# A change to a kernel

A Trainium2 kernel in raw Bass. Each change is traced through the code before it is run; then its result is given, and at the end why.

## The inputs

From the reference program:

~~~python
D_MODEL = 1024
BATCH = 1
SEQ = 256
DEPTH = 2
GRID_W = 64
Q_BLOCK = 128
EPS = 1e-6
MIN_FORGET = 1e-20
A_HEADS = 6
A_KV_HEADS = 2
A_GROUP = A_HEADS // A_KV_HEADS
A_HEAD_DIM = 64
A_AXIS_DIM = A_HEAD_DIM // 2
ROPE_THETA = 10000.0
A_WIDTH = A_HEADS * A_HEAD_DIM
A_KV_WIDTH = A_KV_HEADS * A_HEAD_DIM
B_HEADS = 4
B_HEAD_DIM = 48
B_V_DIM = 2 * B_HEAD_DIM
B_QK_WIDTH = B_HEADS * 2 * B_HEAD_DIM
B_WIDTH = B_HEADS * B_V_DIM
C_HEADS = 4
C_KEY_DIM = 64
C_VAL_DIM = 64
C_KEY_WIDTH = C_HEADS * C_KEY_DIM
C_VAL_WIDTH = C_HEADS * C_VAL_DIM
C_CHUNK = 16
D_MIX = A_WIDTH + B_WIDTH + C_VAL_WIDTH
IN_SPLITS = (A_WIDTH, A_KV_WIDTH, A_KV_WIDTH,
             B_QK_WIDTH, B_QK_WIDTH, B_WIDTH,
             C_KEY_WIDTH, C_KEY_WIDTH, C_KEY_WIDTH, C_VAL_WIDTH, C_VAL_WIDTH)
IN_COLS = A_WIDTH + 2 * A_KV_WIDTH + 2 * B_QK_WIDTH + B_WIDTH + 3 * C_KEY_WIDTH + 2 * C_VAL_WIDTH
D_FF = 2816
CONV_W = 3
MIX_WIDTH = D_MODEL
GROUP_WIDTH = MIX_WIDTH // 4
MIX_HEAD_DIM = 64
def setup_inputs(seed=0):
    out = dict(first_inputs(seed))
    for name, value in second_inputs(seed + 1).items():
        if name != "x":
            out[name + "_2"] = value
    return out
def setup_inputs(seed=0):
    import zlib
    import numpy as np
    out = dict(_drawn_inputs(seed))
    spreads = {}
    factors = {'a_q_norm': 8.0,
     'a_k_norm': 8.0,
     'b_q_norm': 3.301,
     'b_k_norm': 3.329,
     'b_sub_norm': 3.078,
     'c_out_norm': 4.299,
     'conv_b': 2.855,
     'mla_q_norm_2': 8.0,
     'mla_kv_norm_2': 7.128,
     'cf_dw_b_2': 4.908,
     'cf_ln_g_2': 7.369,
     'cf_ln_b_2': 7.287,
     'swa_sinks_2': 8.0,
     'mix_norm_g_2': 5.044}
    for name, (base, spread) in spreads.items():
        noise = np.random.default_rng([zlib.crc32(name.encode()), seed]).standard_normal(out[name].shape)
        drawn = base * np.exp(spread * noise) if base else spread * noise
        out[name] = __import__('jax').numpy.asarray(drawn.astype(out[name].dtype))
    for name, factor in factors.items():
        out[name] = (out[name] * factor).astype(out[name].dtype)
    return out
~~~

## The kernel

This version passes the check below. Parts that the changes do not touch are left out, as marked.

~~~python
import math
from contextlib import ExitStack
import numpy as np
import concourse.bass as bass
from concourse import mybir
from concourse.alu_op_type import AluOpType as ALU
F32 = mybir.dt.float32
F32R = mybir.dt.float32r
I32 = mybir.dt.int32
U32 = mybir.dt.uint32
ACT = mybir.ActivationFunctionType
AX = mybir.AxisListType
P = 128
SEQ = 256
TT = SEQ // P
D = 1024
DC = D // P
# ... lines 18 to 23 left out
A_HEADS, A_KV, A_DIM = 6, 2, 64
B_HEADS, B_DIM = 4, 48
B_V = 2 * B_DIM
C_HEADS, C_DIM = 4, 64
# ... lines 28 to 37 left out
M_QK = M_NOPE + M_ROPE
CF_K = 31
S_HEADS, S_KV, S_DIM, WINDOW = 4, 2, 64, 128
PH, NK, TOPK = 8, 128, 16
LEVELS = [1, 2, 4, 8, 16, 32, 64]
SLOTS = 4
class Chain:
    def __init__(self, sem):
        self.sem, self.n = sem, 0
# ... lines 47 to 50 left out
class Kernel:
    def __init__(self, nc, ctx, ins, out):
        self.nc, self.ctx, self.ins, self.out = nc, ctx, ins, out
        self.sems = {}
        self.x = self.sb("x", [P, TT, D], F32)
        self.hT_hi = self.sb("hT_hi", [P, DC, SEQ], F32R)
        self.hT_lo = self.sb("hT_lo", [P, DC, SEQ], F32R)
        self.raw = self.sb("w_raw", [P, SLOTS, D], F32)
        self.w_hi = self.sb("w_hi", [P, SLOTS, 512], F32R)
        self.w_lo = self.sb("w_lo", [P, SLOTS, 512], F32R)
        self.ident = self.sb("ident", [P, P], F32)
        self.iota = self.sb("iota", [P, NK], F32)
        self.sem_names = ([f"raw{i}_in" for i in range(SLOTS)] + ["w_hi_done", "w_lo_done", "w_used"])
        for n in self.sem_names:
            self.sem(n)
        self.restart()
    def sb(self, name, shape, dt, ctx=None):
        return (ctx or self.ctx).enter_context(self.nc.sbuf_tensor(name, shape, dt))
    def ps(self, name, shape, ctx):
        return ctx.enter_context(self.nc.psum_tensor(name, shape, F32))
    def sem(self, name):
        if name not in self.sems:
            self.sems[name] = self.ctx.enter_context(self.nc.semaphore(name))
        return self.sems[name]
    def restart(self):
        self.half = 0
        self.ahead = 0
# ... lines 78 to 89 left out
        for q, (src, width) in enumerate(pieces):
            self.load_piece(sp, self.half // 2 + q, src, width)
    def load_piece(self, sp, p, src, width=512, rep=0):
        if p >= SLOTS:
            sp.wait_ge(self.sem("w_lo_done"), 2 * (p - SLOTS + 1) + 2 * SLOTS * rep)
        dst = self.raw[:, p % SLOTS, 0:2 * width]
        sp.dma_start(dst, src).then_inc(self.sem(f"raw{p % SLOTS}_in"), 16)
# ... lines 97 to 110 left out
    def row_half(self, pe, k, c, banks, width=512, rep=0):
        pe.wait_ge(self.sem("w_lo_done"), k + 1 + 2 * SLOTS * rep)
        hi, lo = self.w_hi[:, k % SLOTS, 0:width], self.w_lo[:, k % SLOTS, 0:width]
        for t in range(TT):
            cols = slice(t * P, (t + 1) * P)
            self.nc.tensor.matmul(banks[t], self.hT_hi[:, c, cols], hi, start=(c == 0), stop=False)
            self.nc.tensor.matmul(banks[t], self.hT_hi[:, c, cols], lo, start=False, stop=False)
            last = self.nc.tensor.matmul(banks[t], self.hT_lo[:, c, cols], hi, start=False, stop=(c == DC - 1))
        last.then_inc(self.sem("w_used"), 1)
    def col_half(self, pe, k, bank, rep=0):
        pe.wait_ge(self.sem("w_lo_done"), k + 1 + 2 * SLOTS * rep)
        for j in range(4):
# ... lines 123 to 127 left out
            last = self.nc.tensor.matmul(bank, lo, self.hT_hi[:, c, :], start=False, stop=(c == DC - 1))
        last.then_inc(self.sem("w_used"), 1)
    def out_half(self, pe, k, act_hi, act_lo, acc, h, start, stop, rep=0):
        pe.wait_ge(self.sem("w_lo_done"), k + 1 + 2 * SLOTS * rep)
        hi, lo = self.w_hi[:, k % SLOTS, :], self.w_lo[:, k % SLOTS, :]
        for t in range(TT):
            cols = slice(t * P, (t + 1) * P)
# ... lines 135 to 137 left out
            last = self.nc.tensor.matmul(bank, act_lo[:, cols], hi, start=False, stop=stop)
        last.then_inc(self.sem("w_used"), 1)
# ... lines 140 to 143 left out
def bcast_mid(ap, n):
    v = ap.unsqueeze(len(ap.shape) - 1)
    return v.to_broadcast([*ap.shape[:-1], n, ap.shape[-1]])
def bcast_last(ap, n):
    return ap.unsqueeze(len(ap.shape)).to_broadcast([*ap.shape, n])
def rms_rows(K, src, dst, ctx, name, sync=None):
# ... lines 150 to 170 left out
def transpose_split(K, src, gain, ctx, name, sync=None):
    nc = K.nc
    ps = K.ps(f"{name}_ps", [P, DC, 512], ctx)
    turned, hi_done = K.sem(f"{name}_turned"), K.sem(f"{name}_hi_done")
    with nc.Block() as block:
# ... lines 176 to 185 left out
        def _(act):
            for c in range(DC):
                act.wait_ge(turned, c + 1)
                g = 1.0 if gain is None else gain[:, c:c + 1]
                nc.scalar.activation(K.hT_hi[:, c, :], ps[:, c, 0:SEQ], ACT.Copy,
                                     scale=g).then_inc(hi_done, 1)
# ... lines 192 to 202 left out
def project(K, ctx, name, blocks, rows_dst, tiles, cols_dst, after=(), also=None):
# ... lines 204 to 275 left out
    K.ahead = len(after)
def gated_loop(K, ctx, name, n_tiles, n_up, unroll, up_src, down_src, gate_dve, act_in, mult_by, acc):
# ... lines 278 to 285 left out
    up = K.ps(f"{name}_up", [P, 2, n_up, 512], ctx)
# ... lines 287 to 291 left out
    pre_done, gelu_done, act_done, hi_done, lo_done = (
        K.sem(f"{name}_{s}_done") for s in ("pre", "gelu", "act", "hi", "lo"))
# ... lines 294 to 303 left out
    with nc.Block() as block:
# ... lines 305 to 317 left out
        def _(act):
            def gelu(j, n):
# ... lines 320 to 324 left out
                nc.scalar.activation(ge[:, b, :], act_in(up, b), ACT.Gelu).then_inc(gelu_done, 1)
# ... lines 326 to 343 left out
        def _(dve):
# ... lines 345 to 348 left out
            def multiply(j, n):
                b = j % 2
                dve.wait_ge(gelu_done, j + 1 + unroll * n)
                nc.vector.tensor_tensor(ac[:, b, :], ge[:, b, :], mult_by(up, b, j + unroll * n),
                                        ALU.mult).then_inc(act_done, 1)
# ... lines 354 to 393 left out
    K.ahead = 0
def attention(K, ctx, name, groups, probs):
# ... lines 396 to 408 left out
    with nc.Block() as block:
# ... lines 410 to 445 left out
        def _(act):
            for g, gr in enumerate(groups):
# ... lines 448 to 450 left out
                src, scale = (s_ps, gr["scale"]) if gr["bias"] is None else (s_sb, 1.0)
# ... lines 452 to 465 left out
                    nc.vector.tensor_scalar(low[:, g, :], top[:, g, :], -gr["scale"], None,
                                            ALU.mult).then_inc(max_done, 1)
# ... lines 468 to 472 left out
                        ins = nc.vector.scalar_tensor_tensor(s_sb[:, g % 3, u, :], s_ps[:, g % 3, u, :], gr["scale"],
                                                             gr["bias"], ALU.mult, ALU.add)
                else:
                    ins = nc.vector.scalar_tensor_tensor(s_sb[:, g % 3], s_ps[:, g % 3], gr["scale"],
                                                         gr["bias"], ALU.mult, ALU.add)
# ... lines 478 to 508 left out
def turn_heads(K, ctx, name, sources, dst):
    nc = K.nc
    ps = K.ps(f"{name}_ps", [P, 4, 2, SEQ], ctx)
# ... lines 512 to 515 left out
    with nc.Block() as block:
# ... lines 517 to 533 left out
        def _(dve):
            for g in range(1, groups, 2):
                dve.wait_ge(turned, g + 1)
                m = min(2, n - 2 * g)
                nc.vector.tensor_copy(dst[0:d, 2 * g:2 * g + m, :], ps[0:d, g % 4, 0:m]).then_inc(out_odd, 1)
# ... lines 539 to 592 left out
def mixer_a(K, rows, gains, cos_sin, mix):
    nc = K.nc
    nh = A_HEADS + A_KV
    with ExitStack() as ctx:
# ... lines 597 to 615 left out
        for t in range(TT):
            for h in range(0, A_HEADS, 2):
                hs = (h, h + 1)
                groups.append(dict(
                    t=t, q=[T[:, i, t * P:(t + 1) * P] for i in hs],
                    k=[T[:, A_HEADS + i // (A_HEADS // A_KV), :] for i in hs],
                    scale=A_DIM ** -0.5, bias=None, sink=None, mix=None,
# ... lines 623 to 633 left out
def mixer_b(K, rows, c0, gains, g0, lam_rows, lconst, alibi, mix):
# ... lines 635 to 637 left out
    with ExitStack() as ctx:
# ... lines 639 to 665 left out
        with ExitStack() as c2:
# ... lines 667 to 670 left out
            for t in range(TT):
                for h in range(B_HEADS):
                    groups.append(dict(
                        t=t, q=[T[:, 2 * h + u, t * P:(t + 1) * P] for u in range(2)],
                        k=[T[:, 2 * B_HEADS + 2 * h + u, :] for u in range(2)],
                        scale=B_DIM ** -0.5, bias=alibi[:, t, h, :], sink=None, mix=nlam,
# ... lines 677 to 684 left out
def mixer_c(K, cols, rows, c0, gains, logits, lb_weights, masks, mix):
    nc = K.nc
    HT = C_HEADS * C_DIM // P
    with ExitStack() as ctx:
        sb = lambda n, s, d=F32: K.sb(n, s, d, ctx)
# ... lines 690 to 705 left out
        S = {n: K.sem(f"c_{n}") for n in ("lb1", "lb2", "sig", "f", "ln", "exp", "X", "upd", "prod", "copied", "out", "diag")}
# ... lines 707 to 709 left out
        with nc.Block() as block:
            @block.vector
            def _(dve):
                K.dve.link(dve, nc.vector.tensor_reduce(mx[:, 0:HT], lg, AX.X, ALU.max))
                nc.vector.tensor_tensor(v3(pr), lg, bcast_last(mx[:, 0:HT], L), ALU.subtract).then_inc(S["lb1"], 1)
# ... lines 715 to 735 left out
            def _(act):
                act.wait_ge(S["lb1"], 1)
                nc.scalar.activation(m2, pr, ACT.Exp).then_inc(S["lb2"], 1)
                nc.scalar.activation(E[:, 0].rearrange("p a h s -> p (a h s)"),
                                     cols[:, HT:3 * HT, :].rearrange("p a s -> p (a s)"), ACT.Sigmoid).then_inc(S["sig"], 1)
# ... lines 741 to 832 left out
        with ExitStack() as c2:
            o = K.ps("c_out", [P, TT, 512], c2)
            with nc.Block() as block:
                @block.tensor
                def _(pe):
                    for t in range(TT):
                        for h in range(C_HEADS):
                            v = lambda c: rows[:, c, c0 + h * C_DIM:c0 + (h + 1) * C_DIM]
                            dst = o[:, t, h * C_DIM:(h + 1) * C_DIM]
# ... lines 842 to 848 left out
        dst = mix[:, :, D - C_HEADS * C_DIM:D]
# ... lines 850 to 854 left out
def first_layer(K, l):
    nc, I = K.nc, K.ins
    with ExitStack() as ctx:
        cols = K.sb("p1_cols", [P, 104 + 4], F32, ctx)
        lconst = K.sb("p1_consts", [P, 4], F32, ctx)
        loads, cols_in = K.sem("small_in"), K.sem("cols_in")
        with ExitStack() as c1:
            gains = K.sb("p1_rows", [P, I["rows1"].shape[1]], F32, c1)
            rows = K.sb("row_products", [P, TT, ROW1_W], F32, c1)
            chans = K.sb("col_products", [P, COL1[1] // P, SEQ], F32, c1)
            cos_sin = K.sb("axial_cos_sin", [P, 2, TT, 256], F32, c1)
            alibi = K.sb("alibi", [P, TT, B_HEADS, SEQ], F32, c1)
            masks = K.sb("scan_masks", [P, 1 + len(LEVELS), P], U32, c1)
            mix = K.sb("mixed", [P, TT, D], F32, c1)
            blocks, c = [], 0
            for b, (_, w) in enumerate(ROW1):
                blocks.append((layer_row(I[f"w_in_r{b}"], l), w, c))
                c += w
            tiles = layer_row(I["w_in_c"], l)
# ... lines 874 to 877 left out
            def small(sp):
                sp.dma_start(cols[:], layer_row(I["cols1"], l)).then_inc(cols_in, 16)
                K.prefetch(sp, first_pieces(blocks, tiles))
                for dst, src in ((gains[:], layer_vec(I["rows1"], l).partition_broadcast(P)),
                                 (lconst[:], layer_vec(I["lconst"], l).partition_broadcast(P)),
                                 (cos_sin[:], I["cos_sin"]), (alibi[:], I["alibi"]), (masks[:], I["masks"])):
                    sp.dma_start(dst, src).then_inc(loads, 16)
                sp.wait_ge(cols_in, 16)
            with ExitStack() as c2:
                rms_rows(K, K.x, mix, c2, "norm1", small)
                K.ahead = SLOTS
                transpose_split(K, mix, cols[:, 0:DC], c2, "turn1")
            with ExitStack() as c2:
                project(K, c2, "in1", blocks, rows, tiles, chans, first_pieces(out_blocks, None), (loads, 5 * 16))
# ... lines 892 to 898 left out
            mixer_c(K, chans, rows, 1792, gains[:, gc:gl], cols[:, 104:108], lconst[:, 2:4], masks, mix)
# ... lines 900 to 907 left out
        with ExitStack() as c1:
            h = K.sb("ffn_in", [P, TT, D], F32, c1)
            with ExitStack() as c2:
                rms_rows(K, K.x, h, c2, "norm2")
                transpose_split(K, h, cols[:, DC:2 * DC], c2, "turn3")
        with ExitStack() as c1:
            acc = K.ps("ffn_acc", [P, TT, 2, 512], c1)
            cv = K.sb("ffn_conv", [P, 2, SEQ], F32, c1)
            taps = cols[:, 16:104].rearrange("p (i q) -> p i q", q=4)
            tap_done = [K.sem(f"ffn_tap{q}_done") for q in range(2)]
            def conv(dve, up, b, i, done):
                g = up[:, b, 0, 0:SEQ]
# ... lines 920 to 928 left out
            gated_loop(K, c1, "ffn", FT, 2, 4,
                       up_src, down_src,
                       conv, lambda up, b: cv[:, b, :], lambda up, b, i: up[:, b, 1, 0:SEQ], acc)
# ... lines 932 to 941 left out
def rotary_table(K, positions, inv_freq, table):
# ... lines 943 to 949 left out
    with ExitStack() as ctx:
# ... lines 951 to 955 left out
        with nc.Block() as block:
# ... lines 957 to 961 left out
            def _(dve):
                link = lambda ins: K.dve.link(dve, ins)
                V = nc.vector
                dve.wait_ge(loads, 32)
                link(V.tensor_copy(pos[:], pos_i[:]))
                for t in range(TT):
                    ins = V.tensor_scalar(ang[:, 1, t, :], inv[:], pos[:, t:t + 1], None, ALU.mult)
                link(ins)
                link(V.tensor_scalar(k[:, 0], ang[:, 1], 1.0 / (2 * math.pi), MAGIC, ALU.mult, ALU.add))
                link(V.tensor_scalar(k[:, 1], k[:, 0], MAGIC, None, ALU.subtract))
                link(V.scalar_tensor_tensor(r[:, 0], k[:, 1], -C1, ang[:, 1], ALU.mult, ALU.add))
                link(V.scalar_tensor_tensor(ang[:, 0], k[:, 1], -C2, r[:, 0], ALU.mult, ALU.add))
                link(V.scalar_tensor_tensor(r[:, 1], k[:, 1], -C3, ang[:, 0], ALU.mult, ALU.add))
                link(V.tensor_scalar(r[:, 0], r[:, 1], math.pi / 2, None, ALU.add))
                link(V.tensor_scalar(k[:, 0], r[:, 0], math.pi, -2 * math.pi, ALU.is_gt, ALU.mult))
                link(V.tensor_tensor(r[:, 0], r[:, 0], k[:, 0], ALU.add))
                V.tensor_scalar(r[:], r[:], EDGE, -EDGE, ALU.min, ALU.max).then_inc(ready, 1)
                dve.wait_ge(ready, 2)
                for c in range(2):
                    for h in range(M_HEADS):
                        V.tensor_copy(table[:, c].rearrange("p (t h) w -> p t h w", t=TT)[:, :, h, :], sc[:, c])
# ... lines 983 to 986 left out
def layer_norm(K, name, src, dst, gain, bias, width):
# ... lines 988 to 990 left out
    with ExitStack() as ctx:
# ... lines 992 to 995 left out
        with nc.Block() as block:
            @block.vector
            def _(dve):
# ... lines 999 to 1008 left out
                for t in range(TT):
                    ins = nc.vector.tensor_scalar(dst[:, t], src[:, t], mv[:, t, 0:1], rt[:, t:t + 1],
                                                  ALU.subtract, ALU.mult)
                K.dve.link(dve, ins)
                for t in range(TT):
                    ins = nc.vector.tensor_tensor(dst[:, t], dst[:, t], gain, ALU.mult)
                K.dve.link(dve, ins)
                for t in range(TT):
                    nc.vector.tensor_tensor(dst[:, t], dst[:, t], bias, ALU.add)
# ... lines 1018 to 1021 left out
def convolutions(K, chans, cols, mix, cf_gain, cf_bias):
    nc = K.nc
    sig, turned, done = K.sem("cf_sigmoid"), K.sem("conv_turned"), K.sem("conv_done")
    with ExitStack() as ctx:
# ... lines 1026 to 1029 left out
        with ExitStack() as c2:
            ps = K.ps("conv_ps", [P, TT, 4, P], c2)
            with nc.Block() as block:
# ... lines 1033 to 1036 left out
                def _(dve):
# ... lines 1038 to 1040 left out
                    tap = lambda c, j: (cols[:, 3 * c + j:3 * c + j + 1] if c < 2 else
                                        cols[:, 6 + CF_K * (c - 2) + j:7 + CF_K * (c - 2) + j])
                    width = lambda c: 3 if c < 2 else CF_K
                    for c in range(4):
                        b = 0.0 if c < 2 else cols[:, 6 + 2 * CF_K + c - 2:7 + 2 * CF_K + c - 2]
# ... lines 1046 to 1070 left out
def mixer_attention(K, rows, gains, table, mix, mb, wb, w_uq, w_ukv):
    nc = K.nc
    SW = M_QR + M_KVR + M_ROPE
    with ExitStack() as ctx:
# ... lines 1075 to 1077 left out
        with ExitStack() as c2:
# ... lines 1079 to 1094 left out
            with ExitStack() as c3:
                ps = K.ps("m_up", [P, 2, TT, 512], c3)
                with nc.Block() as block:
                    @block.tensor
                    def _(pe):
                        for t in range(TT):
                            cs = slice(t * P, (t + 1) * P)
# ... lines 1102 to 1121 left out
            with nc.Block() as block:
# ... lines 1123 to 1127 left out
                def _(dve):
                    for t in range(TT):
                        hs = slice(t * M_HEADS, (t + 1) * M_HEADS)
                        nc.vector.tensor_copy(k2[:, hs, 0:M_NOPE],
                                              kv[:, t, 0:M_HEADS * M_NOPE].rearrange("p (h e) -> p h e", h=M_HEADS))
                        nc.vector.tensor_copy(k2[:, hs, M_NOPE:M_QK],
                                              bcast_mid(kpe[:, t].rearrange("p s w -> p (s w)"), M_HEADS))
# ... lines 1135 to 1142 left out
        for t in range(TT):
            cs = slice(t * P, (t + 1) * P)
            for h in range(0, M_HEADS, 2):
                v = lambda i: (lambda c: kv[:, c, 256 + i * M_V:256 + (i + 1) * M_V])
                groups.append(dict(t=t, q=[TM[:, i, cs] for i in (h, h + 1)], k=[TM[:, M_HEADS + i, :] for i in (h, h + 1)],
                                   scale=M_QK ** -0.5, bias=mb[:, t, :], sink=None, mix=None,
                                   v=[v(i) for i in (h, h + 1)], out=[o[:, t, i * M_V:(i + 1) * M_V] for i in (h, h + 1)]))
            for j in range(S_KV):
# ... lines 1151 to 1153 left out
                groups.append(dict(t=t, q=[TS[:, i, cs] for i in hs], k=[TS[:, S_HEADS + j, :]] * 2,
                                   scale=S_DIM ** -0.5, bias=wb[:, t, 2 * j:2 * j + 2, :], sink=sinks[:, 2 * j:2 * j + 2],
                                   mix=None, v=[vs, vs], out=[o[:, t, 256 + i * S_DIM:256 + (i + 1) * S_DIM] for i in hs]))
        attention(K, ctx, "m_att", groups, sums)
        with nc.Block() as block:
            @block.vector
            def _(dve):
                for t in range(TT):
                    for half, c0 in enumerate((256, 768)):
                        r = sums[:, 4 * t + 2 * half:4 * t + 2 * half + 2, :].rearrange("p a b -> p (a b)")
                        nc.vector.tensor_tensor(mix[:, t, c0:c0 + 256].rearrange("p (h w) -> p h w", h=4),
                                                o[:, t, 256 * half:256 * half + 256].rearrange("p (h w) -> p h w", h=4),
                                                bcast_last(r, 64), ALU.mult)
HALF = NK // 2
BODY = 4
def passes(eng, body, peel_last=False):
    body(0)
    with eng.Fori(1, HALF // BODY - peel_last) as n:
        body(n)
    if peel_last:
        body(HALF // BODY - 1)
def is_first(n):
    return isinstance(n, int) and n == 0
def tile_of(buf, i, part=slice(None)):
    if isinstance(i, int):
# ... lines 1179 to 1187 stand in the diff
        self.ahead = K.ahead
    def take_banks(self, ctx):
        self.up = self.K.ps(f"{self.name}_up", [P, 2, 512], ctx)
    def sync(self, sp):
        K, k0 = self.K, self.k0
        def body(n):
            for j in range(self.ahead if is_first(n) else 0, BODY):
                K.load_piece(sp, k0 // 2 + j, self.src(BODY * n + j), rep=n)
        passes(sp, body)
        for q, (src, width) in enumerate(self.next):
            K.load_piece(sp, k0 // 2 + HALF + q, src, width)
    def scalar(self, act):
        K, k0 = self.K, self.k0
# ... lines 1201 to 1208 stand in the diff
                    K.split_hi(act, k0 + 2 * j + h, rep=n)
                if j > 0 or not is_first(n):
                    gelu(j - 1, n)
        passes(act, body)
        gelu(BODY - 1, rounds - 1)
    def tensor_tile(self, pe, j, n):
        if j >= 2 or not is_first(n):
            pe.wait_ge(self.gelu_done, j - 1 + BODY * n)
        for h in range(2):
# ... lines 1218 to 1223 stand in the diff
class DownPhase:
    def __init__(self, K, ctx, name, act_buf, src, next_pieces, acc, bufs, start, stop):
        self.K, self.act_buf, self.src, self.next, self.acc = K, act_buf, src, next_pieces, acc
        self.hi, self.lo = bufs
        self.k0, self.start, self.stop = K.half, start, stop
        self.hi_done, self.lo_done = K.sem(f"{name}_hi_done"), K.sem(f"{name}_lo_done")
        self.ahead = K.ahead
    sync = UpPhase.sync
    split_lo = UpPhase.split_lo
    end = UpPhase.end
    def scalar(self, act):
        K, k0 = self.K, self.k0
        def body(n):
            for j in range(BODY):
                if j >= 2 or not is_first(n):
                    act.wait_ge(K.sem("w_used"), k0 + 2 * j - 2 + 2 * SLOTS * n)
                K.nc.scalar.activation(self.hi[:, j % 2, :], tile_of(self.act_buf, j + BODY * n),
                                       ACT.Copy).then_inc(self.hi_done, 1)
                for h in range(2):
                    K.split_hi(act, k0 + 2 * j + h, rep=n)
        passes(act, body)
    def act_lo(self, dve, j, n):
        dve.wait_ge(self.hi_done, j + 1 + BODY * n)
        self.K.nc.vector.tensor_tensor(self.lo[:, j % 2, :], tile_of(self.act_buf, j + BODY * n),
                                       self.hi[:, j % 2, :].bitcast(F32), ALU.subtract).then_inc(self.lo_done, 1)
    def tensor_tile(self, pe, j, n):
        pe.wait_ge(self.lo_done, j + 1 + BODY * n)
        last = isinstance(n, int) and n == HALF // BODY - 1 and j == BODY - 1
        for h in range(2):
            self.K.out_half(pe, self.k0 + 2 * j + h, self.hi[:, j % 2, :], self.lo[:, j % 2, :], self.acc, h,
# ... lines 1254 to 1286 stand in the diff
        ins.then_inc(self.multiplied, 1)
    def multiply(self, dve, b, n):
# ... lines 1289 to 1314 stand in the diff
    with K.nc.Block() as block:
        @block.sync
        def _(sp):
            phase.sync(sp)
        @block.scalar
        def _(act):
            phase.scalar(act)
# ... lines 1322 to 1328 stand in the diff
                for j in range(BODY):
                    if down:
                        phase.act_lo(dve, j, n)
# ... lines 1332 to 1340 stand in the diff
            def body(n):
                for j in range(BODY):
                    if gates:
                        gates.tensor(pe, j, n)
# ... lines 1345 to 1351 stand in the diff
    HP = 2 * PH
    NEG_MAX = -3.0e38
    HK = PH * TOPK
    V = nc.vector
    with ExitStack() as ctx:
        sb = lambda n, s, d=F32: K.sb(n, s, d, ctx)
        sc = sb("key_scores", [P, TT, HP, NK])
        top = sb("top_scores", [P, TT, HP, TOPK])
        topi = sb("top_index", [P, TT, HP, TOPK], U32)
        topf = sb("top_index_f", [P, TT, HP, TOPK])
        best = sb("best_scores", [P, TT, PH, TOPK])
        bj = sb("best_index", [P, TT, PH, TOPK], U32)
        part = sb("best_part", [P, TT, 2, HK], U32)
        partf = sb("best_part_f", [P, TT, 2, HK])
        res = sb("chosen_rows", [P, TT, 3, HK])
        sm = sb("gate_sums", [P, TT, PH])
        loads, exp_done = K.sem("keys_in"), K.sem("gate_exp")
        scored, copied = K.sem("keys_scored"), K.sem("keys_copied")
        with ExitStack() as c2:
            keys = K.sb("sub_keys", [P, HP, NK], F32, c2)
            ps = K.ps("key_scores_ps", [P, TT, HP // 4, 4, NK], c2)
# ... lines 1373 to 1391 left out
        K.half_filled = 0
        def fill(dve):
            if K.half_filled < 2 * HALF:
                K.split_lo(dve, phase.k0 + K.half_filled)
# ... lines 1396 to 1401 left out
        with ExitStack() as c2:
            phase.take_banks(c2)
            rest = K.sb("scores_rest", [P, 2, NK], F32, c2)
# ... lines 1405 to 1407 left out
            with nc.Block() as block:
                @block.sync
                def _(sp):
                    phase.sync(sp)
                @block.tensor
                def _(pe):
                    passes(pe, lambda n: [phase.tensor_tile(pe, j, n) for j in range(BODY)])
                def top16(dve, jobs):
                    for src, spare, v, i in jobs:
                        ins = V.max(v[:, 0:8], src)
                    link(dve, ins)
                    for src, spare, v, i in jobs:
                        V.max_index(i[:, 0:8], v[:, 0:8], src)
                        ins = V.match_replace(spare, v[:, 0:8], src, NEG_MAX)
                    link(dve, ins)
                    for src, spare, v, i in jobs:
                        ins = V.max(v[:, 8:16], spare)
                    link(dve, ins)
                    for src, spare, v, i in jobs:
                        ins = V.max_index(i[:, 8:16], v[:, 8:16], spare)
                    return ins
                @block.vector
                def _(dve):
# ... lines 1431 to 1434 left out
                    K.dve.link(dve, V.tensor_copy(topf[:], topi[:]))
                    for t in range(TT):
                        tv = top[:, t].rearrange("p (h a) k -> p h a k", a=2)
                        for h in range(0, PH, 2):
                            for u in range(2):
                                ins = V.tensor_tensor(cand[:, u].rearrange("p (a b) -> p a b", a=TOPK),
                                                      bcast_last(tv[:, h + u, 0, :], TOPK),
                                                      bcast_mid(tv[:, h + u, 1, :], TOPK), ALU.add)
# ... lines 1443 to 1445 left out
                    for t in range(TT):
                        ins = V.tensor_tensor(res[:, t, 2, :].rearrange("p (h k) -> p h k", h=PH), best[:, t],
                                              bcast_last(best[:, t, :, 0], TOPK), ALU.subtract)
                    ins.then_inc(exp_done, 1)
                    for t in range(TT):
                        flat = bj[:, t].rearrange("p h k -> p (h k)")
                        V.tensor_scalar(part[:, t, 0, :], flat, 4, None, ALU.logical_shift_right)
                        ins = V.tensor_scalar(part[:, t, 1, :], flat, 15, None, ALU.bitwise_and)
                    link(dve, ins)
                    link(dve, V.tensor_copy(partf[:], part[:]))
                    for t in range(TT):
                        tf = topf[:, t].rearrange("p (h a) k -> p h a k", a=2)
                        for a in range(2):
                            link(dve, V.tensor_tensor(eq[:], bcast_last(partf[:, t, a, :], TOPK),
                                                      bcast_mid(iota16, HK), ALU.is_equal))
                            for h in range(PH):
                                e = eq[:, h * TOPK:(h + 1) * TOPK, :]
                                ins = V.tensor_tensor(e, e, bcast_mid(tf[:, h, a, :], TOPK), ALU.mult)
# ... lines 1464 to 1466 left out
                            link(dve, V.tensor_reduce(res[:, t, a, :], eq[:], AX.X, ALU.add))
                    while K.half_filled < 2 * HALF:
# ... lines 1469 to 1471 left out
                    for t in range(TT):
                        ins = V.tensor_reduce(sm[:, t, :], g4(t), AX.X, ALU.add)
                    link(dve, ins)
                    link(dve, V.reciprocal(sm[:], sm[:]))
                    for t in range(TT):
                        V.tensor_tensor(g4(t), g4(t), bcast_last(sm[:, t, :], TOPK), ALU.mult)
                @block.scalar
                def _(act):
                    phase.scalar(act)
                    act.wait_ge(exp_done, 1)
                    nc.scalar.activation(res[:, :, 2, :], res[:, :, 2, :], ACT.Exp).then_inc(exp_done, 1)
            phase.end()
        with ExitStack() as c2:
            turn_heads(K, c2, "chosen", [(lambda t, j=j: res[:, t, j, :]) for j in range(3)], chosen)
def second_layer(K, l, table):
    nc, I = K.nc, K.ins
# ... lines 1488 to 1493 left out
    u_src = lambda i0: (lambda i: piece(I["peer_u_c"], l, NK, i + i0))
    v_src = lambda i0: (lambda i: piece(I["peer_v"], l, NK, i + i0))
    ahead = lambda src: [(src(i), 512) for i in range(SLOTS)]
    with ExitStack() as c1:
        gains = K.sb("p2_rows", [P, I["rows2"].shape[1]], F32, c1)
        cols = K.sb("p2_cols", [P, I["cols2"].shape[2]], F32, c1)
        rows = K.sb("row_products2", [P, TT, ROW2_W], F32, c1)
        mix = K.sb("mixed2", [P, TT, D], F32, c1)
        mixn = K.sb("mixed2_normed", [P, TT, D], F32, c1)
        causal = K.sb("causal", [P, TT, SEQ], F32, c1)
        window = K.sb("window", [P, TT, S_HEADS, SEQ], F32, c1)
        w_uq = K.sb("m_w_uq", [P, 2, M_HEADS * M_QK], F32, c1)
        w_ukv = K.sb("m_w_ukv", [P, 512], F32, c1)
        with ExitStack() as c2:
            chans = K.sb("col_products2", [P, 10, SEQ], F32, c2)
            with ExitStack() as c3:
                def small(sp):
                    K.prefetch(sp, first_pieces(in_blocks, in_tiles))
                    for dst, src in ((cols[:], layer_row(I["cols2"], l)),
# ... lines 1513 to 1515 left out
                        sp.dma_start(dst, src).then_inc(loads, 16)
                transpose_split(K, K.x, None, c3, "turn4", small)
            K.ahead = SLOTS
# ... lines 1519 to 1521 left out
            convolutions(K, chans, cols, mix, gains[:, GA:GA + 256], gains[:, GA + 256:GA + 512])
# ... lines 1523 to 1528 left out
            project(K, c2, "out2", out_blocks, mix, None, None, first_pieces([], q_tiles))
        with nc.Block() as block:
            @block.vector
            def _(dve):
                nc.vector.scalar_tensor_tensor(mixn[:], K.x[:], ALPHA, mix[:], ALU.mult, ALU.add)
        g1 = GA + 512 + D
        layer_norm(K, "ln1", mixn, K.x, gains[:, g1:g1 + D], gains[:, g1 + D:g1 + 2 * D], D)
    with ExitStack() as c1:
        chosen = K.sb("chosen", [P, 3, SEQ], F32, c1)
        act = [K.sb("expert_act0", [P, HALF, SEQ], F32, c1)]
        with ExitStack() as c2:
            transpose_split(K, K.x, None, c2, "turn6")
        with ExitStack() as c2:
            qT = K.sb("peer_qT", [P, 2 * PH, SEQ], F32, c2)
            with ExitStack() as c3:
                project(K, c3, "peer_q", [], None, q_tiles, qT, ahead(u_src(0)))
# ... lines 1545 to 1561 stand in the diff
                @block.vector
                def _(dve):
                    xv = K.x[:].rearrange("p t (h n) -> p t h n", h=2)
                    for t in range(TT):
                        nc.vector.scalar_tensor_tensor(xv[:, t], xv[:, t], ALPHA, acc[:, t], ALU.mult, ALU.add)
    with ExitStack() as c2:
        ln2 = K.sb("ln2_rows", [P, 2 * D], F32, c2)
        with nc.Block() as block:
            @block.sync
            def _(sp):
                sp.dma_start(ln2[:], layer_vec(I["ln2_rows"], l).partition_broadcast(P)).then_inc(late, 16)
                sp.wait_ge(late, 16)
        layer_norm(K, "ln2", K.x, K.x, ln2[:, 0:D], ln2[:, D:2 * D], D)
    K.clear()
def constants():
    f = np.float32
# ... lines 1578 to 1599 left out
    return {
        "causal": by_token(causal)[:, :, 0],
        "window": by_token(window),
        "iota": np.broadcast_to(np.arange(NK, dtype=f), (P, NK)),
# ... lines 1604 to 1618 left out
def layouts(a):
# ... lines 1620 to 1628 left out
    for b, (c0, w) in enumerate(ROW1):
# ... lines 1630 to 1641 left out
    for i, (c0, w) in enumerate(ROW2):
# ... lines 1643 to 1648 left out
    out["sub_keys"] = b["peer_sub_keys"].reshape(L, 2 * PH, NK, P).transpose(0, 3, 1, 2)
    out["peer_u_c"] = b["peer_u"].reshape(L, NK, NK, DC, P).transpose(0, 1, 4, 3, 2).reshape(L * NK, P, D)
    out["peer_v"] = b["peer_v"].reshape(L * NK, P, D)
    out["positions"] = b["positions"].reshape(TT, P).T
    return out
def build(nc, ins, out, layers=(True, True)):
    with ExitStack() as ctx:
        K = Kernel(nc, ctx, ins, out)
        first = K.sem("first_in")
        with nc.Block() as block:
            @block.sync
            def _(sp):
                sp.dma_start(K.x[:], ins["x"].rearrange("b (t p) d -> p (b t) d", p=P)).then_inc(first, 16)
                sp.dma_start(K.ident[:], ins["ident"]).then_inc(first, 16)
                sp.dma_start(K.iota[:], ins["iota"]).then_inc(first, 16)
# ... lines 1664 to 1686 left out
    arrays, ins = {}, {}
    for name, a in laid.items():
        arrays[f"in_{name}"] = np.ascontiguousarray(a)
        ins[name] = nc.dram_tensor(f"in_{name}", a.shape, mybir.dt.from_np(a.dtype), kind="ExternalInput").ap()
# ... lines 1691 to 1694 left out
~~~

## The check

Each version is built for the chip and then run in the instruction-level simulator with its race detector on. The run must end, and the outputs must be finite and agree with the reference within bounds. A version can fail by a data race, a semaphore race, a deadlock, NaN or inf, wrong values, a read of memory that it has not written, or a refusal by the build. The simulator fills memory that was never written with NaN and refuses most reads of bytes that still belong to an earlier tile.

## Change 1, to the kernel above

~~~diff
--- before.py
+++ after.py
@@ -1179,9 +1179,10 @@
         return buf[:, i, part]
     return buf[:, bass.ds(i, 1), part].rearrange("p a s -> p (a s)")
 class UpPhase:
-    def __init__(self, K, ctx, name, act_buf, src, next_pieces):
-        self.K, self.act_buf, self.src, self.next = K, act_buf, src, next_pieces
+    def __init__(self, K, ctx, name, act_buf, src, next_pieces, spare=None):
+        self.K, self.act_buf, self.src, self.next, self.spare = K, act_buf, src, next_pieces, spare
         self.k0, self.name = K.half, name
+        self.scaled = K.sem(f"{name}_scaled")
         if ctx is not None:
             self.take_banks(ctx)
         self.gelu_done = K.sem(f"{name}_gelu_done")
@@ -1201,8 +1202,13 @@
         rounds = HALF // BODY
         def gelu(j, n):
             act.wait_ge(K.sem("w_used"), k0 + 2 * j + 2 + 2 * SLOTS * n)
-            K.nc.scalar.activation(tile_of(self.act_buf, j + BODY * n), self.up[:, j % 2, 0:SEQ],
-                                   ACT.Gelu).then_inc(self.gelu_done, 1)
+            if self.spare is None:
+                dst = tile_of(self.act_buf, j + BODY * n)
+            else:
+                dst = self.spare[:, j % 2, :]
+                if j >= 2 or not is_first(n):
+                    act.wait_ge(self.scaled, j - 1 + BODY * n)
+            K.nc.scalar.activation(dst, self.up[:, j % 2, 0:SEQ], ACT.Gelu).then_inc(self.gelu_done, 1)
         def body(n):
             for j in range(BODY):
                 for h in range(2):
@@ -1218,6 +1224,10 @@
             self.K.col_half(pe, self.k0 + 2 * j + h, self.up[:, j % 2, 0:SEQ], rep=n)
     def split_lo(self, dve, j, h, n):
         self.K.split_lo(dve, self.k0 + 2 * j + h, rep=n)
+    def scale(self, dve, j, n):
+        dve.wait_ge(self.gelu_done, j + 1 + BODY * n)
+        a = tile_of(self.act_buf, j + BODY * n)
+        self.K.nc.vector.tensor_tensor(a, a, self.spare[:, j % 2, :], ALU.mult).then_inc(self.scaled, 1)
     def end(self):
         self.K.half += 2 * HALF
         self.K.ahead = len(self.next)
@@ -1254,33 +1264,35 @@
                             start=(self.start and is_first(n) and j == 0), stop=self.stop and last, rep=n)
 class GatePhase:
     TOK = 8
-    def __init__(self, K, name, act_buf, i0, iota, chosen, bufs, ps):
-        self.K, self.act_buf, self.i0, self.iota, self.chosen = K, act_buf, i0, iota, chosen
+    def __init__(self, K, name, acts, iota, chosen, bufs, ps):
+        self.K, self.acts, self.iota, self.chosen = K, acts, iota, chosen
         self.one, self.wgt, self.ps = *bufs, ps
-        self.eq_done, self.weighed, self.made, self.multiplied, self.moved = (
-            K.sem(f"{name}_{s}") for s in ("eq_done", "weighed", "made", "multiplied", "moved"))
+        self.eq_done, self.weighed, self.made, self.multiplied, self.moved, self.ones = (
+            K.sem(f"{name}_{s}") for s in ("eq_done", "weighed", "made", "multiplied", "moved", "ones"))
     def picks(self, j, b, n):
         t = self.TOK
         if isinstance(n, int):
             return self.chosen[:, j, 2 * t * n + t * b:2 * t * n + t * (b + 1)]
         return self.chosen[:, j, bass.ds(n * (2 * t) + t * b, t)]
+    def fill_ones(self, pool, tiles):
+        self.K.nc.gpsimd.memset(self.acts[1][:, tiles, :], 1.0).then_inc(self.ones, 1)
     def first_keys(self, dve, b, n):
         V = self.K.nc.vector
-        V.tensor_tensor(self.wgt[:, b], bcast_last(self.picks(0, b, n), HALF),
-                        bcast_mid(self.iota[:, self.i0:self.i0 + HALF], self.TOK), ALU.is_equal).then_inc(self.eq_done, 1)
+        V.tensor_tensor(self.wgt[:, b], bcast_last(self.picks(0, b, n), NK),
+                        bcast_mid(self.iota, self.TOK), ALU.is_equal).then_inc(self.eq_done, 1)
     def weigh(self, pool, b, n):
         pool.wait_ge(self.eq_done, b + 1 + 2 * n)
-        self.K.nc.gpsimd.tensor_tensor(self.wgt[:, b], self.wgt[:, b], bcast_last(self.picks(2, b, n), HALF),
+        self.K.nc.gpsimd.tensor_tensor(self.wgt[:, b], self.wgt[:, b], bcast_last(self.picks(2, b, n), NK),
                                        ALU.mult).then_inc(self.weighed, 1)
     def second_keys(self, dve, b, n):
         V = self.K.nc.vector
         V.tensor_tensor(self.one[:, b], bcast_last(self.picks(1, b, n), NK),
                         bcast_mid(self.iota, self.TOK), ALU.is_equal).then_inc(self.made, 1)
-    def tensor_bank(self, pe, b, n):
+    def group(self, pe, b, n):
         pe.wait_ge(self.made, b + 1 + 2 * n)
         pe.wait_ge(self.weighed, b + 1 + 2 * n)
-        if b or not is_first(n):
-            pe.wait_ge(self.moved, 2 * n - 1 + 2 * b)
+        if not is_first(n):
+            pe.wait_ge(self.moved, 2 * n - 1 + b)
         for u in range(self.TOK):
             ins = self.K.nc.tensor.matmul(self.ps[:, b, u, :], self.one[:, b, u, :], self.wgt[:, b, u, :],
                                           start=True, stop=True)
@@ -1289,26 +1301,42 @@
         dve.wait_ge(self.multiplied, b + 1 + 2 * n)
         t = self.TOK
         cols = (slice(2 * t * n + t * b, 2 * t * n + t * (b + 1)) if isinstance(n, int) else bass.ds(n * (2 * t) + t * b, t))
-        a = self.act_buf[:, :, cols].rearrange("p i t -> p t i")
-        self.K.nc.vector.tensor_tensor(a, a, self.ps[:, b], ALU.mult).then_inc(self.moved, 1)
-    def vector(self, dve, j, n, after):
+        for half, buf in enumerate(self.acts):
+            a = buf[:, :, cols].rearrange("p i t -> p t i")
+            ins = self.K.nc.vector.tensor_tensor(a, a, self.ps[:, b, :, half * HALF:(half + 1) * HALF], ALU.mult)
+        ins.then_inc(self.moved, 1)
+    def vector(self, dve, phase, j, n, after):
+        if after == 1 and (j > 0 or not is_first(n)):
+            if is_first(n) and j == 1:
+                dve.wait_ge(self.ones, 1)
+            phase.scale(dve, *((j - 1, n) if j else (BODY - 1, n - 1)))
         if (j, after) == (0, 0):
             self.first_keys(dve, 0, n)
-        elif (j, after) == (0, 1):
+        elif (j, after) == (1, 0):
             self.second_keys(dve, 0, n)
         elif (j, after) == (1, 1) and not is_first(n):
             self.multiply(dve, 1, n - 1)
         elif (j, after) == (2, 0):
             self.first_keys(dve, 1, n)
-        elif (j, after) == (2, 1):
+        elif (j, after) == (3, 0):
             self.second_keys(dve, 1, n)
         elif (j, after) == (3, 1):
+            if is_first(n):
+                dve.wait_ge(self.ones, 2)
             self.multiply(dve, 0, n)
     def tensor(self, pe, j, n):
         if j == 1 and not is_first(n):
-            self.tensor_bank(pe, 1, n - 1)
+            self.group(pe, 1, n - 1)
         elif j == 3:
-            self.tensor_bank(pe, 0, n)
+            self.group(pe, 0, n)
+    def gpsimd(self, pool):
+        def body(n):
+            self.weigh(pool, 0, n)
+            if is_first(n):
+                self.fill_ones(pool, slice(BODY, HALF))
+            self.weigh(pool, 1, n)
+        self.fill_ones(pool, slice(0, BODY))
+        passes(pool, body)
 def peer_phase(K, phase, gates):
     last = HALF // BODY - 1
     down = isinstance(phase, DownPhase)
@@ -1322,7 +1350,7 @@
         if gates:
             @block.gpsimd
             def _(pool):
-                passes(pool, lambda n: [gates.weigh(pool, b, n) for b in range(2)])
+                gates.gpsimd(pool)
         @block.vector
         def _(dve):
             def body(n):
@@ -1332,9 +1360,10 @@
                     for h in range(2):
                         phase.split_lo(dve, j, h, n)
                         if gates:
-                            gates.vector(dve, j, n, h)
+                            gates.vector(dve, phase, j, n, h)
             passes(dve, body)
             if gates:
+                phase.scale(dve, BODY - 1, last)
                 gates.multiply(dve, 1, last)
         @block.tensor
         def _(pe):
@@ -1345,7 +1374,7 @@
                     phase.tensor_tile(pe, j, n)
             passes(pe, body, peel_last=down and phase.stop)
             if gates:
-                gates.tensor_bank(pe, 1, last)
+                gates.group(pe, 1, last)
     phase.end()
 def choose_experts(K, l, qT, iota16, chosen, phase):
     nc, I = K.nc, K.ins
@@ -1545,17 +1574,18 @@
             up = UpPhase(K, None, "up0", act[0], u_src(0), ahead(u_src(HALF)))
             choose_experts(K, l, qT, K.iota[:, 0:TOPK], chosen, up)
         act.append(K.sb("expert_act1", [P, HALF, SEQ], F32, c1))
-        one = K.sb("onehot_second", [P, 2, GatePhase.TOK, NK], F32, c1)
-        wgt = K.sb("onehot_first_gated", [P, 2, GatePhase.TOK, HALF], F32, c1)
-        gps = K.ps("gates_ps", [P, 2, GatePhase.TOK, HALF], c1)
         with ExitStack() as c2:
-            up = UpPhase(K, c2, "up1", act[1], u_src(HALF), ahead(v_src(0)))
-            peer_phase(K, up, GatePhase(K, "gate0", act[0], 0, K.iota[:], chosen, (one, wgt), gps))
+            one = K.sb("onehot_second", [P, 2, GatePhase.TOK, NK], F32, c2)
+            wgt = K.sb("onehot_first_gated", [P, 2, GatePhase.TOK, NK], F32, c2)
+            gelu = K.sb("expert_gelu", [P, 2, SEQ], F32, c2)
+            gps = K.ps("gates_ps", [P, 2, GatePhase.TOK, NK], c2)
+            up = UpPhase(K, c2, "up1", act[1], u_src(HALF), ahead(v_src(0)), gelu)
+            peer_phase(K, up, GatePhase(K, "gates", act, K.iota[:], chosen, (one, wgt), gps))
         with ExitStack() as c2:
             acc = K.ps("peer_acc", [P, TT, 2, 512], c2)
             bufs = [K.sb(f"expert_{x}", [P, 2, SEQ], F32R, c2) for x in ("hi", "lo")]
             down = DownPhase(K, c2, "down0", act[0], v_src(0), ahead(v_src(HALF)), acc, bufs, True, False)
-            peer_phase(K, down, GatePhase(K, "gate1", act[1], HALF, K.iota[:], chosen, (one, wgt), gps))
+            peer_phase(K, down, None)
             down = DownPhase(K, c2, "down1", act[1], v_src(HALF), [], acc, bufs, False, True)
             peer_phase(K, down, None)
             with nc.Block() as block:
~~~

### Trace

1. The hunks in order.
 - UpPhase constructor: a `spare` argument and a semaphore `{name}_scaled`.
 - `gelu`: with a spare, writes `spare[:, j % 2, :]` and waits `scaled`.
 - `scale`: a new VectorE product on `act_buf` tile j+4n.
 - GatePhase: takes both `acts`, adds `ones`, widens `wgt` from 64 to 128 columns, changes the `moved` wait.
 - `multiply`: two VectorE products, one on each act buffer, one `moved` increment.
 - `vector`: `second_keys` moves earlier, `scale` is added at `after == 1`, and there are waits on `ones`.
 - `gpsimd`: two memsets of act1 around `weigh`.
 - `peer_phase`: a final `scale`; both down phases lose their gates.
 - `second_layer`: `one`, `wgt`, `gelu` and `gps` move into the scope of up1.

2. PSUM. `gps` is 2·8·128·4 = 8192 bytes, four banks; each b has two. `up` is 2·512·4 = 4096 bytes, two banks. The total is six of eight. Each matmul output is 512 bytes and lies in one bank. Each is `start=True, stop=True` and nothing accumulates across them, so clearing the bank's written-bits does no harm. `acc` comes after that scope closes and takes four banks. Closed.

3. SBUF, in bytes per partition. Fixed tensors: x 8192, hT 16384, raw 16384, w_hi and w_lo 16384, ident 512, iota 512; sum 58368. `chosen` 3072 gives 61440. Two act buffers of 65536 give 192512. `one` 8192, `wgt` 8192 and `gelu` 2048 give 210944. The Trainium skill's SBUF page gives about 208 KiB usable. That leaves about 1,900 for the rotary table and anything else in unprinted lines. The table has 2·8·w elements; w = 16 would take 1024 bytes, w = 32 exactly 2048. The width's line is left out. The former up1 scope came to 204800 and the former down scope to 208896 with its 4096 of `hi`/`lo`, so the peak grows by 2048. The printed lines show no overflow; a small doubt stays.

4. The `moved` counts. `multiply` order is (0,0), (1,0), (0,1), (1,1), ..., giving 1, 2, 3, 4. `group(0,n)` waits 2n-1, which is `multiply(0,n-1)`. `group(1,n)` waits 2n, which is `multiply(1,n-1)`. With n=1 in the loop, `group(1, n-1)` waits 0, and bank pair 1 has no earlier reader. At n=15, `group(0,15)` waits 29 and the final `group(1,15)` waits 30. Correct.

5. Reuse of `one` and `wgt`. `first_keys(0,n)` follows `multiply(0,n-1)`, which waited `multiplied` 2n-1, so the matmuls reading slot 0 are over, and through `weighed` so is the pool's write. `first_keys(1,n)` at (2,0) follows `multiply(1,n-1)` at (1,1). `second_keys` at (1,0) and (3,0) have the same cover. Closed by `dve.wait_ge(self.multiplied, b + 1 + 2 * n)`.

6. The spare. `gelu(2,0)` writes slot 0 after `scaled` reaches 1, that is `scale(0,0)`. `gelu(0,1)` waits 3, `scale(2,0)`, slot 0 again. `scale` waits `gelu_done` j+1+4n, so tile 5 (j=1, n=1) waits 6. Both directions are ordered.

7. Initialisation of act1. The first memset fills tiles 0 to 3 and raises `ones` to 1; VectorE waits for it at (1,1) of n=0, before `scale(0,0)`. The second fills tiles 4 to 63; `multiply(0,0)` waits 2 at (3,1). Later scales of tiles 4 and up follow that wait on the same queue. GpSimd touches SBUF only, through memset and product. No unwritten read.

8. Can it hang? `scale(0,n)` at (1,1) needs `gelu(0,n)`, issued by ScalarE after the high halves of tile 1, and the PE's tile 0, whose low halves VectorE has already issued. `gelu(2,n)` needs `scale(0,n)`, already issued at (1,1). `multiply(0,0)` needs PE `group(0,0)`, which stands after PE tile 2; that needs `gelu(0)` and w_lo of tile 2, both earlier. The second memset needs only `first_keys(0,0)`. The tail `scale(3,15)` waits 64 gelus, and `gelu(BODY - 1, rounds - 1)` provides the last. No cycle.

9. Values. act1 starts as 1, and each element is multiplied by its gelu and its gate, in either order. Gate columns 0:64 go to act0 and 64:128 to act1, in line with `bcast_mid(self.iota, self.TOK)`. If the order of the read-modify-writes held, the result would be right.

10. That order is the next question: `scale` updates one tile over all 256 tokens, `multiply` updates all 64 tiles over 8 tokens. They now intersect on act1, both on VectorE. Formerly successive multiplies touched disjoint columns. At n=0, step (3,1): `phase.scale(dve, 2, 0)` writes tile 2, tokens 0 to 255. Then come the waits `ones` 2 and `multiplied` 1, the product on act0, and the product that reads and writes act1[:, 0:64, 0:8], tile 2 included. Does any wait cover completion of `scale(2,0)`, `scaled` = 3?

11. VectorE itself never waits on `scaled`; only ScalarE does, in `gelu`. `ones` comes from GpSimd and does not follow `scaled`. `multiplied` 1 comes from PE `group(0,0)`, which waits `made` 1 and `weighed` 1 and stands behind PE tile 2, which waits `gelu_done` 1. None follows `scale(2,0)`, nor `scale(1,0)`. The wait in `scale(2,0)` for `gelu_done` 3 carries `scaled` 1, so only `scale(0,0)` is covered.

12. Does the engine's queue supply the order? The Trainium skill's VectorE page warns that the drain does not make a same-engine read-after-write safe without a semaphore. It also records that one intervening VectorE op removed the stale read on silicon, and the act0 product does stand between. That is an observation of values, not a declared order. The kernel's other dependent VectorE pairs in view carry a link even when another instruction lies between: in `layer_norm`, t=0's result is used after t=1's instruction, and `K.dve.link(dve, ins)` stands before the use.

13. The reverse direction is open too. `multiply(0,0)` writes tile 3's tokens 0 to 7; at n=1, (0,1), `scale(3,0)` rewrites tile 3. Between lie split_lo twice and `first_keys`. `moved` 1 is awaited only by PE `group(0,1)` later. The same holds at (1,1) for n≥1: `scale(0,n)`, then `multiply(1,n-1)` at once. At the end, `scale(3,15)` precedes `multiply(1,15)` with no wait on `scaled`.

14. Weighing. Counts, banks, initialisation and values hold. The overlapping act1 updates have no semaphore edge between them on any schedule, first at `scale(1,0)`/`scale(2,0)` against `multiply(0,0)`. The forecast is a data race reported on act1. The tight SBUF total is the second possibility. A pass remains possible if the detector credits VectorE's queue order.

Verdict before the run: it fails with a data race (chance of passing: 20 in 100).

### Result

The version failed with a data race.

~~~text
RaceCondition: Single-core race (core 0)
READ(expert_act1) without proper synchronization with prior op WRITE(expert_act1) which is DVE instruction #1961, but this READ is only synchronized with DVE instructions through #1960.
Prior Instruction I-8575 : DVE TensorTensor wait:S[up1_gelu_done]>=2 out=[dt.float32@expert_act1_set+256:[[16384, 128], [1, 256]]] in=[dt.float32@expert_act1_set+256:[[16384, 128], [1, 256]], dt.float32@expert_gelu_set+256:[[512, 128], [1, 256]]] op=AluOpType.mult  update:S[up1_scaled]++1
Current Instruction I-8586 : DVE TensorTensor out=[dt.float32@expert_act1_set:[[16384, 128], [1, 8], [256, 64]]] in=[dt.float32@expert_act1_set:[[16384, 128], [1, 8], [256, 64]], dt.float32@gates_ps_set+64:[[2048, 128], [128, 8], [1, 64]]] op=AluOpType.mult  update:S[gates_moved]++1
~~~

## Trying a fix

Steps 10 and 11 found it: DVE #1961, `I-8575`, waiting `up1_gelu_done` 2, is `scale(1,0)` on tile 1; `I-8586` is the act1 product of `multiply(0,0)`, covered only through #1960. Step 13 has the reverse direction. Each side must await `scaled` or `moved`.

~~~diff
--- before.py
+++ after.py
@@ -1229,4 +1229,5 @@
         a = tile_of(self.act_buf, j + BODY * n)
         self.K.nc.vector.tensor_tensor(a, a, self.spare[:, j % 2, :], ALU.mult).then_inc(self.scaled, 1)
+        dve.wait_ge(self.scaled, j + 1 + BODY * n)
     def end(self):
         self.K.half += 2 * HALF
@@ -1306,4 +1307,5 @@
             ins = self.K.nc.vector.tensor_tensor(a, a, self.ps[:, b, :, half * HALF:(half + 1) * HALF], ALU.mult)
         ins.then_inc(self.moved, 1)
+        dve.wait_ge(self.moved, b + 1 + 2 * n)
     def vector(self, dve, phase, j, n, after):
         if after == 1 and (j > 0 or not is_first(n)):
~~~

After each `scale`, VectorE awaits `scaled` j+1+4n, 64 at the tail; after each `multiply`, `moved` b+1+2n, 32 at the tail. Both directions on act1 are then ordered, and each wait needs only instructions already issued, so no cycle arises. No space is added. The remaining risk is a fault the first one hid, such as `group(1, 0)` waiting for `moved` 0, or wrong values. Chance of passing: 85 in 100.

The patched version passed the check.

The pass confirms that ordering `scale` and `multiply` in both directions satisfies the race detector, though the patched version was not run on a chip; neither wait was tested alone. Both await real completions, so the fault is cured, but with more order than needed: `scale(1, n)` is awaited at once, though `multiply(0, n)` comes only after `scale(2, n)`, whose own wait for `scaled` covers it too. The wait after `scale(0, n)` is needed from n = 1 on, since `multiply(1, n-1)` is the next call. The same waits could stand directly before the dependent product. The forecast's `moved` 0 did no harm.

## Why change 1 failed

The rule comes from the message: issue order between two VectorE instructions does not count as synchronization; a wait or an explicit drain has to reach the earlier write's completion. Before the change act1 needed none: ScalarE wrote it in `up1`, its gate products ran in the later block of `down0`, and successive products took disjoint token columns.

On a chip the harm is unclear, not run: the Trainium skill's VectorE page measured stale reads between consecutive operations, gone with one operation between. Several stand between the reported pair, but only the act0 product between `scale(2,0)` and the same act1 product, and the page offers this as a measurement, not a guarantee.

The trace in hindsight. Steps 10 and 11 decided it. Step 10 asked about `scale(2,0)`; the pair reported is `scale(1,0)`, which steps 11 and 14 include. Step 1 is wrong three times: `second_keys` moves later, from (0, 1) and (2, 1) to (1, 0) and (3, 0); only down0 loses its gates, since down1 already had `None`; and the buffer `gelu` is new, not moved. None of these is the cause of the race. Step 3's table size rested on left-out lines; the run reached the simulator, which settles that SBUF fits. Step 13's reverse hazard is real by the code, and the patched version orders it by awaiting `moved` b+1+2n after every `multiply`; no run tested that direction alone.

To carry over. When a change makes two in-place VectorE updates cut one buffer along different axes, find for each overlapping pair a semaphore wait or an explicit drain that reaches the earlier write's completion, in both directions; queue order does not satisfy this checker.
